# A change to a kernel

A Trainium2 kernel in raw Bass. Each change is traced through the code before it is run; then its result is given, and at the end why.

## The inputs

From the reference program:

~~~python
D_MODEL = 1024
BATCH = 1
SEQ = 256
DEPTH = 1
ROPE_THETA = 10000.0
NORM_EPS = 1e-6
Q_BLOCK = 128
MLA_HEADS = 8
MLA_NOPE_DIM = 64
MLA_ROPE_DIM = 32
MLA_QK_DIM = MLA_NOPE_DIM + MLA_ROPE_DIM
MLA_V_DIM = 64
MLA_Q_LORA = 768
MLA_KV_LORA = 256
MLA_WIDTH = MLA_HEADS * MLA_V_DIM
DIFF_HEADS = 4
DIFF_HEAD_DIM = 64
DIFF_V_DIM = 2 * DIFF_HEAD_DIM
DIFF_WIDTH = DIFF_HEADS * DIFF_V_DIM
N_BRANCHES = 2
IN_WIDTH = MLA_Q_LORA + MLA_KV_LORA + MLA_ROPE_DIM + 3 * DIFF_WIDTH + N_BRANCHES * D_MODEL
N_EXPERTS = 32
TOP_K = 4
D_EXPERT = D_MODEL
SWIGLU_ALPHA = 1.702
SWIGLU_LIMIT = 7.0
kernel_name = 'hybrid_mla_diffattn_gated_moe'
~~~

The reference program's inputs, by name, type and shape:

~~~text
x: float32 [1, 256, 1024]
attn_norm: float32 [1, 1024]
w_in: float32 [1, 1024, 4640]
mla_q_lat_norm: float32 [1, 768]
mla_kv_lat_norm: float32 [1, 256]
mla_w_uq: float32 [1, 768, 768]
mla_w_ukv: float32 [1, 256, 1024]
mla_q_norm: float32 [1, 96]
mla_k_norm: float32 [1, 96]
diff_q_norm: float32 [1, 64]
diff_k_norm: float32 [1, 64]
diff_lambda_q1: float32 [1, 64]
diff_lambda_k1: float32 [1, 64]
diff_lambda_q2: float32 [1, 64]
diff_lambda_k2: float32 [1, 64]
diff_subln: float32 [1, 128]
w_branch_mla: float32 [1, 512, 1024]
w_branch_diff: float32 [1, 512, 1024]
w_out: float32 [1, 1024, 1024]
ffn_norm: float32 [1, 1024]
w_router: float32 [1, 1024, 32]
b_router: float32 [1, 32]
w_mlp1: float32 [1, 32, 1024, 2048]
b_mlp1: float32 [1, 32, 2048]
w_mlp2: float32 [1, 32, 1024, 1024]
b_mlp2: float32 [1, 32, 1024]
~~~

## The kernel

This version passes the check below. Parts that the changes do not touch are left out, as marked.

~~~python
import math
from contextlib import ExitStack
import numpy as np
import concourse.bass as bass
from concourse import mybir
F32 = mybir.dt.float32
F32R = mybir.dt.float32r
I32 = mybir.dt.int32
ALU = mybir.AluOpType
ACT = mybir.ActivationFunctionType
AX = mybir.AxisListType
P = 128
SEQ, D = 256, 1024
NM = SEQ // P
KD = D // P
EPS = 1e-6
HA, NOPE, ROPE_A, VA = 8, 64, 32, 64
# ... lines 18 to 20 left out
HD, DD = 4, 64
SUB, DV = 2 * HD, 2 * DD
WA, WD = HA * VA, HD * DV
# ... lines 24 to 27 left out
ROUNDS = SEQ // SLOTS
# ... lines 29 to 32 left out
O_DQ = Q_LORA + KV_LORA + ROPE_A
O_DK, O_DV, O_GATE = O_DQ + WD, O_DQ + 2 * WD, O_DQ + 3 * WD
KVW = KV_LORA + ROPE_A
HALF = 512
RING, SLOT = 12, 2048
HEAD_RING = 8
BUFFERS = RING - 1 - HEAD_RING
HEAD_HOMES, HI_HOMES = (0, 1, 2, 3, 6, 7, 8, 9), (4, 5, 10)
DOUBLE, QUAD = 2 * SLOT, 4 * SLOT
EXTRA = 2
WIDE = RING // 2 + EXTRA
QUADS = WIDE // 2
ONCE = (46, 47, 59)
WIDE_FROM = 22
FRONT_PAIRS = 5
UP_HALVED = (6, 7)
# ... lines 49 to 55 stand in the diff
CYCLE = 2 * JOB_CHUNKS
FRONT, LAST = FRONT_PAIRS * JOB_CHUNKS, (PAIRS - FRONT_PAIRS) // 2
assert CYCLE % WIDE == 0 and ONCE[2] == FRONT - 1 and FRONT_PAIRS + 2 * LAST + 1 == PAIRS
BIG = 1e30
QKA_ORDER = (0, 4, 1, 5, 2, 6, 3, 7)
SENTINEL = 3e38
FAR = 1024.0
def head_chunks():
    out = []
    for c0, n in ((O_Q, Q_LORA // 2), (O_Q + Q_LORA // 2, Q_LORA // 2), (O_KV, KVW), (O_DQ, WD), (O_DK, WD)):
        out += [("w_in", k, KD // 2, c0, n) for k in (0, KD // 2)]
    out += [("w_uq", k, 2, 0, HA * QK_A) for k in range(0, KQ, 2)]
    out += [("w_ukv", 0, KKV, 0, HA * (NOPE + VA))]
    out += [("w_in", k, KD // 2, O_DV, WD) for k in (0, KD // 2)]
    for g in range(2 * D // HALF):
        out += [("w_in", k, KD // 2, O_GATE + g * HALF, HALF) for k in (0, KD // 2)]
    out += [("w_bd", 0, WD // P, h * HALF, HALF) for h in range(2)]
# ... lines 73 to 75 left out
HEAD = head_chunks()
# ... lines 77 to 113 left out
HEAD_AT = [P * sum(nk * cols for _, _, nk, _, cols in HEAD[:n]) for n in range(NHEAD)]
def chunk_index(matrix, k, c0):
    return next(n for n, (w, k0, nk, c, _) in enumerate(HEAD) if (w, c) == (matrix, c0) and k0 <= k < k0 + nk)
def build(nc, x, x_turned, g_turned, q_lat_norm, kv_lat_norm, b1, b2, head_w, expert_q, last_q, rows, out):
    ctx = ExitStack()
    with ctx:
        def sb(name, cols, dt=F32, parts=P):
            return ctx.enter_context(nc.sbuf_tensor(name, [parts, cols], dt))
        sems = {}
        def sem(name):
            if name not in sems:
                sems[name] = ctx.enter_context(nc.semaphore(name))
            return sems[name]
        with nc.sbuf_tensor("ring_s", [P, RING * SLOT], F32R) as ring_s, \
             nc.sbuf_tensor("feat_s", [P, KD * SEQ], F32R) as feat_s, \
# ... lines 129 to 133 left out
        feat_r = sb("feat_r", KD * SEQ)
# ... lines 135 to 141 left out
        qkT_r = sb("qkT_r", 2 * HA * SEQ)
# ... lines 143 to 146 left out
        partial = late_r[:, DOUBLE + 3 * HALF - SEQ:]
# ... lines 148 to 151 left out
        acc = v3(acc_r[:], NM)
# ... lines 153 to 165 left out
        o_b = qkd_r[:, 0:NM * WD].rearrange("p (m h d) -> p m h d", m=NM, h=HD)
# ... lines 167 to 183 left out
        ident, before, ones = sb("ident", P), sb("before", P), sb("ones", P)
# ... lines 185 to 191 left out
        ssq = sb("ssq", 64)
        rstd = sb("rstd", 64)
# ... lines 194 to 203 left out
        weightT = sb("weightT", SEQ, parts=2 * E)
        fullest = sb("fullest", 2)
        fullest_i = sb("fullest_i", 1, I32)
# ... lines 207 to 209 left out
        ring_used = sem("ring_used")
# ... lines 211 to 214 left out
        def head_slot(n, cols=SLOT):
            s = HEAD_HOMES[n % HEAD_RING]
            return ring[:, s * SLOT:s * SLOT + cols]
# ... lines 218 to 222 left out
        def split_views(n):
            _, _, nk, _, cols = HEAD[n]
            lo = HEAD_HOMES[n % HEAD_RING] * SLOT
            lo = ring_s[:, lo:lo + nk * cols]
            if n == NHEAD - 2:
                return tok_s[:, 0:nk * cols], lo
            hi = HI_HOMES[(n if n < NHEAD - 2 else n - 2) % BUFFERS] * SLOT
            return ring_s[:, hi:hi + nk * cols], lo
# ... lines 231 to 236 left out
        def weights_at(t):
            return (2 * t if t < HD else t + HD) % 4
# ... lines 239 to 246 left out
        def _(sp):
            for n, (_, _, nk, _, cols) in enumerate(HEAD):
                src = head_w[HEAD_AT[n]:HEAD_AT[n] + P * nk * cols].rearrange("(p n) -> p n", p=P)
                if n < 2:
                    for q in range(2):
                        c = slice(q * 2 * SEQ, (q + 1) * 2 * SEQ)
                        if n == 0:
                            sp.dma_start(tok_r[:, c], x_turned[:, c]).then_inc(sem(f"xT_landed{q}"), 16)
                        c = slice(q * 2 * cols, (q + 1) * 2 * cols)
                        sp.dma_start(head_slot(n, nk * cols)[:, c], src[:, c])\
                          .then_inc(head_landed[n] if q else sem(f"first_landed{n}"), 16)
                    if n == 0:
                        sp.dma_start(tok_r[:, 4 * SEQ:], x_turned[:, 4 * SEQ:]).then_inc(sem("xT_landed2"), 16)
                    continue
                if 4 <= n < 4 + NM:
                    sp.dma_start(acc[:, n - 4], x[(n - 4) * P:(n - 3) * P, :]).then_inc(sem(f"x_landed{n - 4}"), 16)
# ... lines 263 to 269 left out
                sp.dma_start(head_slot(n, nk * cols), src).then_inc(head_landed[n % HEAD_RING], 16)
# ... lines 271 to 276 left out
            for n in firsts:
                place, s_ = ring_place(n), slot_of(n)
                if in_quad(n):
# ... lines 280 to 285 left out
                    continue
# ... lines 287 to 292 left out
                elif s_ == 0:
                    sp.wait_ge(sem("valued"), HD + HA // 2)
# ... lines 295 to 330 left out
            for u, (q, part) in enumerate(UNITS):
                c = KD + u // 2
                home = end_home(c)[:, u % 2 * SLOT:(u % 2 + 1) * SLOT]
                if u % 2 == 0:
                    sp.wait_ge(ring_used, NHEAD + FRONT + CYCLE * LAST + c - WIDE + 1)
                if u < len(UNITS) - 1:
                    sp.dma_start(home, last_q[q, part]).then_inc(unit_landed[u], 16)
                else:
                    for a in range(2):
                        cols = slice(a * SLOT // 2, (a + 1) * SLOT // 2)
                        sp.dma_start(home[:, cols], last_q[q, part, :, cols]).then_inc(unit_landed[u + a], 16)
            sp.wait_ge(sem("counted"), 1)
            most = sp.value_load(fullest_i[0:1, 0:1], min_val=0, max_val=SEQ)
# ... lines 344 to 350 stand in the diff
                    sp.sem_inc(landed[end_slot(c)], 16)
                with sp.Fori(1, ROUNDS) as r:
                    with sp.If(most > r * SLOTS):
                        with sp.Fori(0, PAIRS // 2) as j:
                            load_pair(1, 2 * j, r * (PAIRS // 2) + j - (FRONT_PAIRS + 1) // 2)
                            load_pair(0, 2 * j + 1, r * (PAIRS // 2) + j - FRONT_PAIRS // 2)
                        sp.wait_ge(sem("rounds_added"), r)
                        for m in range(NM):
                            sp.dma_start(out[m * P:(m + 1) * P, :], acc[:, m]).then_inc(sem("stored"), 16)
                        sp.wait_ge(sem("stored"), 16 * STORES + 16 * NM * r)
                        sp.sem_inc(sem("round_steps"), 1)
        @block.gpsimd
        def _(pool):
# ... lines 364 to 425 left out
            for m in range(NM):
                pool.wait_ge(sem("qka_inverted"), m + 1)
                pool.wait_ge(sem("qka_scaled"), 3 * m + 3)
                for h in range(0, 2 * HA, HA // 2):
                    r = rstd[:, 8 + 16 * m + h:8 + 16 * m + h + HA // 2]
# ... lines 431 to 437 left out
        def _(pe):
            def turn(dst, src, rows=P):
                return pe.transpose(dst, src, ident[0:rows, 0:rows])
            def split_part(banks, n, ks, ms=range(NM)):
                name, k0, nk, _, cols = HEAD[n]
                i = SPLIT.index(n)
                first = 4 if name == "w_ba" else 0
                kmax = KD if name in ("w_in", "w_out") else 4
                pe.wait_ge(sem("lo_ready"), 2 * i - (0 if ks[-1] >= k0 + nk // 2 else 1))
                hi, lo = (v3(v, nk) for v in split_views(n))
                for m in ms:
                    for k in ks:
                        for left, right in ((0, hi), (0, lo), (1, hi)):
                            mm = pe.matmul(banks[m][:, 0:cols], featT[left][:, first + k, m * P:(m + 1) * P], right[:, k - k0, :],
# ... lines 452 to 468 left out
            def project(u, c0):
                i = chunk_index("w_in", 0, c0)
                split_product(unit(u), (i, i + 1))
            def first_part(n, ks, hi_sem, hi_count, lo_sem, lo_count):
                banks, cols = unit(0), HEAD[n][4]
# ... lines 474 to 476 left out
                for left, right in ((0, hi), (1, hi), (0, lo)):
# ... lines 478 to 481 left out
                    for k in ks:
                        for m in range(NM):
                            mm = pe.matmul(banks[m][:, 0:cols], featT[left][:, k, m * P:(m + 1) * P],
# ... lines 485 to 538 left out
            def diff_scores(i):
                if i:
                    pe.wait_ge(sem("scored"), 2 * i)
                for m in range(NM):
                    for a in range(2):
# ... lines 544 to 547 left out
                        if m == NM - 1:
                            mm.then_inc(sem("scores"), 1)
            def scores(s):
                pe.wait_ge(sem("scored"), s - 1)
                for m in range(NM):
                    q = qkaT[0:QK_A, s - SUB, m * P:(m + 1) * P]
                    k = qkaT[0:QK_A, HA + s - SUB, 0:(m + 1) * P]
                    mm = pe.matmul(bank[s % 2][:, m * P:(2 * m + 1) * P], q, k, start=(m == 0), stop=True,
                                   skip_group_check=True)
                mm.then_inc(sem("scores"), 1)
            def probs_turn(t):
                if t == 0:
                    pe.wait_ge(sem("unit_copied"), 2 * 14)
                pe.wait_ge(sem("combined"), NM * (t + 1))
                if t >= 2:
                    pe.wait_ge(sem("probsT_copied"), t - 1)
                for i in range(3):
                    mm = turn(bank[2 + t % 2][:, i * P:(i + 1) * P], scored[:, weights_at(t), i * P:(i + 1) * P])
                mm.then_inc(sem("probs_turned"), 1)
# ... lines 567 to 578 left out
            def pair_values(i):
                pe.wait_ge(sem("probsT_copied"), HD + 2 * i + 2)
                if i >= 2:
                    pe.wait_ge(sem("headed"), HD + i - 1)
                b = bank[4 + i % 2]
                for kt, c in ((0, slice(0, SEQ)), (1, slice(P, SEQ))):
                    for e in range(2):
                        mm = pe.matmul(b[e * VA:(e + 1) * VA, c], va[:, kt, 2 * i + e, :],
                                       probsT[:, e, 0:2 * P] if kt == 0 else probsT[:, e, 2 * P:3 * P],
                                       start=(kt == 0), stop=(kt == 1), skip_group_check=True)
                mm.then_inc(sem("valued"), 1)
            def gate_part(s, m, ks=(0, 1)):
                g, q = s // 4, s % 4
                n = chunk_index("w_in", 0, O_GATE + g * HALF) + q // 2
                if q == 0 and g == 3:
                    pe.wait_ge(sem("gates_copied"), 2 * g - 1 + m)
                elif q == 0 and m == 0 and g >= 1:
                    pe.wait_ge(sem("gates_copied"), 2 * g)
                mm = split_part((bank[6], bank[7]), n, tuple(2 * q + k for k in ks), (m,))
                if q == 3 and m == 0 and g == 2:
                    mm.then_inc(sem("gate_half"), 1)
            HEADS = SUB + HA
            def o_b_turn(m):
                pe.wait_ge(sem("ob_ready"), m + 1)
                pe.wait_ge(sem("scored"), HEADS - 1 + m)
                for i in range(HD):
                    mm = turn(bank[m][:, i * P:(i + 1) * P], o_b[:, m, i, :])
                mm.then_inc(sem("o_turned"), 1)
            n0 = chunk_index("w_in", 0, O_DV)
# ... lines 608 to 611 left out
            gate_part(0, 0)
            gate_part(0, 1)
            diff_scores(1)
            gate_part(1, 0)
            probs_turn(0)
            gate_part(1, 1)
            values(0)
            gate_part(2, 0)
            gate_part(2, 1)
            gate_part(3, 0)
            probs_turn(1)
            gate_part(3, 1)
            values(1)
            diff_scores(2)
            gate_part(4, 0)
            gate_part(4, 1)
            diff_scores(3)
            gate_part(5, 0)
            gate_part(5, 1)
            probs_turn(2)
            gate_part(6, 0)
            values(2)
            gate_part(6, 1)
            gate_part(7, 0)
            probs_turn(3)
            gate_part(7, 1)
            values(3)
            pe.wait_ge(sem("qka_ready"), 4 * NM)
            pe.wait_ge(sem("scored"), SUB)
            for p_, i in enumerate(QKA_ORDER):
                if p_ in (4, 5):
                    pe.wait_ge(sem("headed"), HD - 5 + p_)
                elif p_ >= 6:
                    pe.wait_ge(sem("gates_copied"), p_ - 3)
                for a in range(2):
                    for m in range(NM):
                        mm = turn(bank[p_][0:QK_A, (2 * a + m) * P:(2 * a + m + 1) * P], qka[:, m, 2 * i + a, :])
# ... lines 649 to 670 stand in the diff
            for m in range(NM):
                pe.wait_ge(sem("gates_copied"), 7 + m)
                pe.wait_ge(sem("featT_ready"), 1 + m)
                split_part((bank[6], bank[7]), chunk_index("w_bd", 0, 0), range(HD), (m,))
            pe.wait_ge(sem("headed"), HD + HA // 2)
            split_product((bank[4], bank[5]), (chunk_index("w_bd", 0, HALF),))
            pe.wait_ge(sem("featT_ready"), 4)
            def turn_half(src, h, done, ready):
                for m in range(NM):
                    pe.wait_ge(ready, 2 * h + m + 1)
# ... lines 681 to 684 left out
            split_product((bank[0], bank[1]), (chunk_index("w_ba", 0, 0),))
            split_part((bank[2], bank[3]), chunk_index("w_ba", 0, HALF), range(HD), (0,))
            turn_half(merged, 0, sem("merged_turned"), sem("merged_ready"))
            split_part((bank[2], bank[3]), chunk_index("w_ba", 0, HALF), range(HD), (1,))
            n = chunk_index("w_out", 0, 0)
# ... lines 690 to 696 left out
            def h_turn(h, m):
                pe.wait_ge(sem("h_ready"), 2 * h + m + 1)
                for i in range(4):
                    k = 4 * h + i
                    mm = turn(bank[4 + 2 * h + m][:, i * P:(i + 1) * P], acc[:, m, k * P:(k + 1) * P])
# ... lines 702 to 732 left out
            def last_quarter(chunk, ks, a):
                pe.wait_ge(sem("lo_ready"), 2 * SPLIT.index(chunk))
                hi, lo = (v3(v, HEAD[chunk][2]) for v in split_views(chunk))
                cols = slice(a * HALF // 2, (a + 1) * HALF // 2)
                for k in ks:
                    for left, right in ((0, hi), (0, lo), (1, hi)):
                        mm = pe.matmul(bank[1 if a else 3][:, 0:HALF // 2], featT[left][:, k, P:], right[:, k - HEAD[chunk][1], cols],
# ... lines 740 to 750 left out
            part_logits(0, slice(0, SEQ))
# ... lines 752 to 763 left out
            for a in range(2):
                pe.wait_ge(sem("h_ready"), 4 + a)
                for i in range(2):
                    k = 4 + 2 * a + i
                    mm = turn(bank[7 - a][:, i * P:(i + 1) * P], acc[:, 1, k * P:(k + 1) * P])
                mm.then_inc(sem("t_turned"), 1)
            pe.wait_ge(sem("tT_copied"), 5)
            part_logits(1, slice(P, SEQ)).then_inc(sem("partials"), 1)
# ... lines 772 to 788 left out
            def weights_turn():
                pe.wait_ge(sem("placed"), NM + 2 * NM * (ROUNDS - 1) + 1)
                for m in range(NM):
                    mm = turn(bank[2][0:2 * E, SEQ + m * P:SEQ + (m + 1) * P], weight_v[:, m, 0:2 * E])
# ... lines 793 to 954 left out
                            weights_turn()
                        if ahead:
                            pe.wait_ge(sem("onehot_ready"), j + 2)
                            gather(0)
                if ahead:
                    pe.wait_ge(sem("acc_added"), 4 * j + 2)
                    start_u(0, j + 1)
                if first:
                    pe.wait_ge(sem("counted"), 1)
                scatter(1, j, second)
# ... lines 965 to 975 stand in the diff
                with pe.Fori(1, ROUNDS) as r:
                    with pe.If(most > r * SLOTS):
                        with pe.Fori(0, PAIRS // 2) as j:
                            pair(1, r * (PAIRS // 2) + j - (FRONT_PAIRS + 1) // 2, ahead=False)
                            pair(0, r * (PAIRS // 2) + j - FRONT_PAIRS // 2, ahead=False)
        @block.scalar
        def _(act):
            act.dma_start(g_col[:], g_turned).then_inc(sem("gain_landed"), 16)
            def x_hi(k):
                act.activation(featT[0][:, k], xT_raw[:, k], ACT.Copy, scale=g_col[:, k:k + 1]).then_inc(sem("x_hi"), 1)
            def x_square(m):
                act.wait_ge(sem(f"x_landed{m}"), 16)
                act.activation(qkd_r[:, m * D:(m + 1) * D], acc[:, m], ACT.Square, accum_out=ssq[:, m:m + 1])\
                   .then_inc(sem("x_squared"), 1)
            def chunk_hi(n, halves=1):
# ... lines 991 to 996 left out
                _, _, nk, _, cols = HEAD[n]
                for a in range(halves):
                    c = slice(a * nk * cols // halves, (a + 1) * nk * cols // halves)
                    ins = act.copy(split_views(n)[0][:, c], head_slot(n, nk * cols)[:, c])
# ... lines 1001 to 1004 left out
            def split_hi(i, halves=1):
                chunk_hi(SPLIT[i], halves)
            act.wait_ge(sem("const_set"), 8)
            act.activation(ssq[:, 63:64], eps[:], ACT.Copy)
# ... lines 1009 to 1033 left out
            split_hi(2, 2)
            split_hi(3)
            x_square(0)
            x_square(1)
            split_hi(4)
            act.wait_ge(sem("x_squared"), NM)
            act.activation(ssq[:, 0:NM], ssq[:, 0:NM], ACT.Sqrt, bias=eps[:], scale=1.0 / D).then_inc(sem("x_norm_steps"), 1)
            act.wait_ge(sem("x_norm_steps"), 2)
            def project_copy(u, m, dst, n):
                act.activation(dst, bank[2 * (u % 4) + m][:, 0:n], ACT.Copy, scale=rstd[:, m:m + 1])\
                   .then_inc(sem("unit_copied"), 1)
            for u, c0 in enumerate((O_Q, O_Q + Q_LORA // 2, O_KV)):
                if u:
                    split_hi(2 * u + 3)
                act.wait_ge(ring_used, chunk_index("w_in", 4, c0) + 1)
# ... lines 1049 to 1053 left out
                if u:
                    split_hi(2 * u + 4)
            act.wait_ge(sem("unit_copied"), 6)
            for m in range(NM):
                act.activation(xn[:, m, 0:Q_LORA], qlat[:, m], ACT.Square, accum_out=ssq[:, 4 + m:5 + m])\
                   .then_inc(sem("lat_squared"), 1)
                act.activation(xn[:, m, Q_LORA:], kvlat[:, m, 0:KV_LORA], ACT.Square, accum_out=ssq[:, 6 + m:7 + m])\
                   .then_inc(sem("lat_squared"), 1)
            act.wait_ge(sem("lat_squared"), 4)
            act.activation(ssq[:, 4:6], ssq[:, 4:6], ACT.Sqrt, bias=eps[:], scale=1.0 / Q_LORA).then_inc(sem("lat_rooted"), 1)
            act.activation(ssq[:, 6:8], ssq[:, 6:8], ACT.Sqrt, bias=eps[:], scale=1.0 / KV_LORA).then_inc(sem("lat_rooted"), 1)
            split_hi(9)
# ... lines 1066 to 1070 left out
            def qkd_root(h, m):
                r = slice(8 + 16 * m + 8 * h, 16 + 16 * m + 8 * h)
                act.wait_ge(sem("qkd_summed"), 2 * h + m + 1)
                act.activation(ssq[:, r], ssq[:, r], ACT.Sqrt, bias=eps[:], scale=1.0 / DD).then_inc(sem("qkd_rooted"), 1)
            act.wait_ge(ring_used, chunk_index("w_in", 4, O_DQ) + 1)
# ... lines 1076 to 1088 left out
            act.wait_ge(ring_used, chunk_index("w_in", 4, O_DK) + 1)
# ... lines 1090 to 1097 left out
            act.wait_ge(ring_used, chunk_index("w_uq", 4, 0) + 1)
# ... lines 1099 to 1102 left out
            split_hi(10)
            split_hi(11)
            act.wait_ge(ring_used, chunk_index("w_ukv", 0, 0) + 1)
# ... lines 1106 to 1113 left out
            split_hi(12)
# ... lines 1115 to 1123 left out
            split_hi(13)
            act.wait_ge(sem("qka_summed"), NM)
            for m in range(NM):
                act.activation(rstd[:, 16 * m + 8:16 * m + 24], ssq[:, 16 * m + 8:16 * m + 24], ACT.Sqrt, bias=eps[:],
# ... lines 1128 to 1130 left out
            HEADS = SUB + HA
            def oT_copy(i):
                act.wait_ge(sem("o_turned"), i + 1)
                act.wait_ge(ring_used, chunk_index("w_bd", 0, 0) - 1)
                act.wait_ge(sem("sub_gain_scaled"), 1)
                act.activation(featT[0][:, 0:4, i * P:(i + 1) * P], v3(bank[i][:], 4), ACT.Copy, scale=sub_gain)\
                   .then_inc(sem("featT_hi"), 1)
            def oaT_hi(h):
                act.wait_ge(sem("headed"), HD + 2 * h + 2)
                act.wait_ge(ring_used, chunk_index("w_bd", 0, 0))
                act.copy(featT[0][:, 4 + 2 * h:6 + 2 * h, :], o_aT[:, 2 * h:2 * h + 2, :]).then_inc(sem("featT_hi"), 1)
            def exps(s):
                act.wait_ge(sem("maxed"), 2 * (s + 1))
                for m in range(NM):
                    c = slice(0, P) if m == 0 else slice(P, 3 * P)
                    act.activation(scored[:, s % 4, c], scored[:, s % 4, c], ACT.Exp, bias=nmax[:, 2 * s + m:2 * s + m + 1],
                                   accum_out=sums[:, 2 * s + m:2 * s + m + 1]).then_inc(sem("exped"), 1)
            def probsT_copy(t):
                act.wait_ge(sem("probs_turned"), t + 1)
                if t >= 2:
                    act.wait_ge(sem("valued"), t - 1 if t < HD + 2 else HD + (t - HD) // 2)
                act.copy(probsT[:, t % 2], bank[2 + t % 2][:, 0:3 * P]).then_inc(sem("probsT_copied"), 1)
            def gate_copy(g, m):
                act.activation(gates[:, m, g * HALF:(g + 1) * HALF], bank[6 + m][:], ACT.Copy,
                               scale=rstd[:, m:m + 1]).then_inc(sem("gates_copied"), 1)
            def gates_copy(g):
                act.wait_ge(sem("qka_scaled"), 3 * NM)
                act.wait_ge(ring_used, chunk_index("w_in", 4, O_GATE + g * HALF) + 1)
                for m in range(NM):
                    gate_copy(g, m)
            act.wait_ge(sem("lat_ready"), 4)
            exps(0)
            exps(1)
            act.wait_ge(ring_used, chunk_index("w_in", 4, O_DV) + 1)
            for m in range(NM):
                project_copy(13, m, dv[:, m], WD)
            split_hi(14)
            probsT_copy(0)
            exps(2)
            exps(3)
            split_hi(15)
            probsT_copy(1)
            gates_copy(0)
            split_hi(16)
            exps(4)
            exps(5)
            probsT_copy(2)
            exps(6)
            exps(7)
            split_hi(17)
            probsT_copy(3)
            gates_copy(1)
            for p_ in range(0, HA, 2):
                i = QKA_ORDER[p_]
                act.wait_ge(sem("qka_turned"), p_ + 1)
                act.copy(qkaT[0:QK_A, 2 * i:2 * i + 2, :], v3(bank[p_][0:QK_A, :], 2)).then_inc(sem("qkaT_copied0"), 1)
# ... lines 1187 to 1223 stand in the diff
            act.wait_ge(sem("o_turned"), 2)
            load_expert_chunk(act, NHEAD + ONCE[2], ONCE[2] % JOB_CHUNKS, ONCE[2] // JOB_CHUNKS)
            split_hi(22)
            act.wait_ge(sem("gates_copied"), 8)
            for m in range(NM):
                act.activation(gates[:, m], gates[:, m], ACT.Sigmoid).then_inc(sem("gates_ready"), 1)
            oaT_hi(0)
            oaT_hi(1)
            split_hi(23)
            split_hi(24)
            split_hi(25)
# ... lines 1235 to 1241 left out
            split_hi(26)
            split_hi(27, 2)
            def tT_copy(i):
                h, m = i // 2, i % 2
                act.wait_ge(sem("t_turned"), i + 1)
                if i == 1:
                    act.wait_ge(ring_used, chunk_index("w_out", 0, HALF) + 1)
                act.copy(tT[:, 4 * h:4 * h + 4, m * P:(m + 1) * P], v3(bank[4 + i][:], 4)).then_inc(sem("tT_copied"), 1)
            def last_tT_copy(a):
# ... lines 1251 to 1253 left out
                else:
                    act.wait_ge(ring_used, chunk_index("w_out", 4, HALF) + 1)
                act.copy(tT[:, 4 + 2 * a:6 + 2 * a, P:], v3(bank[7 - a][:, 0:HALF // 2], 2)).then_inc(sem("tT_copied"), 1)
            def last_square(a):
                act.wait_ge(sem("h_ready"), 4 + a)
                act.wait_ge(sem("h_squared"), 3 + a)
                act.activation(spare[:, NM * P:NM * P + HALF // 2], acc[:, 1, HALF + a * HALF // 2:HALF + (a + 1) * HALF // 2],
                               ACT.Square, accum_out=ssq[:, 53:54] if a else ssq[:, 60:61]).then_inc(sem("h_squared"), 1)
            def h_square(h, m):
# ... lines 1263 to 1265 left out
                act.activation(spare[:, NM * P:NM * P + HALF], acc[:, m, h * HALF:(h + 1) * HALF],
                               ACT.Square, accum_out=ssq[:, 50 + 2 * h + m:51 + 2 * h + m]).then_inc(sem("h_squared"), 1)
            def h_root(m):
                act.wait_ge(sem("h_squared"), 3 + 2 * m)
                act.wait_ge(sem("h_biased"), 1 + m)
                act.activation(ssq[:, 54 + m:55 + m], ssq[:, 52 + m:53 + m], ACT.Sqrt, bias=ssq[:, 56 + m:57 + m],
                               scale=1.0 / D).then_inc(sem("h_rooted"), 1)
            def t_scale(m):
# ... lines 1274 to 1276 left out
                act.activation(t_sb[:, m], acc[:, m], ACT.Copy, scale=rstd[:, 54 + m:55 + m]).then_inc(sem("t_scaled"), 1)
# ... lines 1278 to 1294 left out
            def pair(j, first=False, second=False, end=False):
# ... lines 1296 to 1306 left out
                act.copy(gatedT, bank[2][:, 0:SEQ]).then_inc(sem("gatedT_copied"), 1)
                if second:
                    act.copy(weightT[:], bank[2][0:2 * E, SEQ:]).then_inc(sem("weightT_steps"), 1)
# ... lines 1310 to 1328 left out
            most = act.value_load(fullest_i[0:1, 0:1], min_val=0, max_val=SEQ)
            with act.If(most > SLOTS):
                act.sem_inc(sem("y_copied0"), 1)
                with act.Fori(1, ROUNDS) as r:
                    with act.If(most > r * SLOTS):
# ... lines 1334 to 1336 left out
        def _(dve):
            chain = [0]
            def link(ins):
                chain[0] += 1
                ins.then_inc(sem("dve_chain"), 1)
                dve.wait_ge(sem("dve_chain"), chain[0])
            tt, ts, stt = dve.tensor_tensor, dve.tensor_scalar, dve.scalar_tensor_tensor
            dve.memset(logit_v[:, :, E:], -SENTINEL).then_inc(sem("sentinels"), 1)
            def split_lo(i, halves=(0, 1)):
                n = SPLIT[i]
                _, _, nk, _, cols = HEAD[n]
                hi, lo = split_views(n)
                if i in (1, 2, 27) and halves == (0,):
                    dve.wait_ge(sem("first_hi"), (1, 2, 27).index(i) + KD // 2 + 1)
                else:
                    dve.wait_ge(sem("hi_ready"), n)
                for a in halves:
                    c = slice(a * nk * cols // 2, (a + 1) * nk * cols // 2)
                    tt(lo[:, c], head_slot(n, nk * cols)[:, c], hi[:, c], ALU.subtract).then_inc(sem("lo_ready"), 1)
# ... lines 1356 to 1374 left out
            for q in range(2):
                x_lo(KD // 2 + 2 * q)
                x_lo(KD // 2 + 2 * q + 1)
                split_lo(1, (q,))
            split_lo(2, (0,))
            split_lo(2, (1,))
            for i in range(3, 9):
                if i == 5:
                    dve.wait_ge(sem("x_norm_steps"), 1)
                    dve.reciprocal(rstd[:, 0:NM], ssq[:, 0:NM]).then_inc(sem("x_norm_steps"), 1)
                split_lo(i)
            dve.wait_ge(sem("small_landed"), 16)
            link(tt(scratch_m[:, 0:2 * DD], lam_in[:, 0:2 * DD], lam_in[:, 2 * DD:], ALU.mult))
# ... lines 1388 to 1390 left out
            link(dve.reciprocal(rstd[:, 4:8], ssq[:, 4:8]))
            for m in range(NM):
                stt(qlat[:, m], qlat[:, m], rstd[:, 4 + m:5 + m], g_qlat, ALU.mult, ALU.mult).then_inc(sem("lat_ready"), 1)
                stt(kvlat[:, m, 0:KV_LORA], kvlat[:, m, 0:KV_LORA], rstd[:, 6 + m:7 + m], g_kvlat, ALU.mult, ALU.mult)\
                    .then_inc(sem("lat_ready"), 1)
            def up_lo(i):
                n = UP[i]
                _, _, nk, _, cols = HEAD[n]
                hi, lo = split_views(n)
                dve.wait_ge(sem("hi_ready"), n)
                tt(lo, head_slot(n, nk * cols), hi, ALU.subtract).then_inc(sem("up_ready"), 1)
# ... lines 1402 to 1406 left out
            def qkd_sum(h, m):
                dve.wait_ge(sem("qkd_squared"), 2 * h + m + 1)
                dve.tensor_reduce(ssq[:, 8 + 16 * m + 8 * h:16 + 16 * m + 8 * h],
                                  v3(tok_r[:, (2 * h + m) * WD:(2 * h + m + 1) * WD], SUB), AX.X, ALU.add)\
                   .then_inc(sem("qkd_summed"), 1)
            def qkd_rotate(h, m):
# ... lines 1413 to 1416 left out
                link(dve.reciprocal(rstd[:, r], ssq[:, r]))
                link(tt(qk, qk, rstd[:, r].unsqueeze(2).broadcast_to([P, SUB, DD]), ALU.mult))
# ... lines 1419 to 1427 left out
            split_lo(9)
# ... lines 1429 to 1444 left out
            for i in range(10, 13):
                split_lo(i)
            for m in range(NM):
                dve.wait_ge(sem("qka_squared"), m + 1)
                dve.tensor_reduce(ssq[:, 8 + 16 * m:24 + 16 * m], v3(squares[m], 2 * HA), AX.X, ALU.add)\
                   .then_inc(sem("qka_summed"), 1)
            def scale_mask(s):
                dve.wait_ge(sem("scores"), s + 1)
                if s >= 4:
                    before_t = (s - 4) // 2 if s - 4 < SUB else s - 4 - HD
                    dve.wait_ge(sem("probs_turned"), before_t + 1)
                scale = DD ** -0.5 if s < SUB else QK_A ** -0.5
                stt(scored[:, s % 4], bank[s % 2][:, 0:3 * P], scale, mask, ALU.mult, ALU.add).then_inc(sem("scored"), 1)
                dve.wait_ge(sem("scored"), s + 1)
                for m in range(NM):
                    c = slice(0, P) if m == 0 else slice(P, 3 * P)
                    dve.tensor_reduce(nmax[:, 2 * s + m:2 * s + m + 1], scored[:, s % 4, c], AX.X, ALU.max, negate=True)\
                       .then_inc(sem("maxed"), 1)
            def combine(i):
# ... lines 1464 to 1467 left out
                link(dve.reciprocal(r, sums[:, 2 * s:2 * s + 4]))
                link(stt(by, sums[:, 2 * s:2 * s + 2], lam[:, 5:6], by, ALU.mult, ALU.mult))
# ... lines 1470 to 1478 left out
            def probs_scale(s):
                dve.wait_ge(sem("exped"), 2 * (s + 1))
                link(dve.reciprocal(rsum[:, 2 * s:2 * s + 2], sums[:, 2 * s:2 * s + 2]))
                for m in range(NM):
                    c = slice(0, P) if m == 0 else slice(P, 3 * P)
                    ts(scored[:, s % 4, c], scored[:, s % 4, c], rsum[:, 2 * s + m:2 * s + m + 1], None, ALU.mult)\
                        .then_inc(sem("combined"), 1)
            def pair_out(i):
                dve.wait_ge(sem("valued"), HD + i + 1)
                dve.tensor_copy(o_aT[:, i, :], bank[4 + i % 2][:, 0:SEQ]).then_inc(sem("headed"), 1)
            def qka_invert(m):
                dve.wait_ge(sem("qka_rooted"), m + 1)
                r = rstd[:, 8 + 16 * m:24 + 16 * m]
                dve.reciprocal(r, r).then_inc(sem("qka_inverted"), 1)
            scale_mask(0)
            for m in range(NM):
                qka_invert(m)
            scale_mask(1)
            dve.wait_ge(sem("lambda_steps"), 2)
            link(tt(lam[:, 4:5], lam[:, 3:4], lam[:, 2:3], ALU.subtract))
            link(ts(lam[:, 5:6], lam[:, 4:5], -LAMBDA_INIT, None, ALU.add))
            combine(0)
            split_lo(13, (0,))
            split_lo(13, (1,))
            scale_mask(2)
            scale_mask(3)
            split_lo(14, (0,))
            diff_out(0)
            combine(1)
            split_lo(14, (1,))
            split_lo(15, (0,))
            split_lo(15, (1,))
            diff_out(1)
            scale_mask(4)
            scale_mask(5)
            split_lo(16, (0,))
            combine(2)
            scale_mask(6)
            scale_mask(7)
            split_lo(16, (1,))
            combine(3)
            diff_out(2)
            split_lo(17, (0,))
            split_lo(17, (1,))
            diff_out(3)
            for p_ in range(1, HA, 2):
                i = QKA_ORDER[p_]
                dve.wait_ge(sem("qka_turned"), p_ + 1)
                dve.tensor_copy(qkaT[0:QK_A, 2 * i:2 * i + 2, :], v3(bank[p_][0:QK_A, :], 2)).then_inc(sem("qkaT_copied1"), 1)
            ts(sub_gain, sub_gain, 1.0 - LAMBDA_INIT, None, ALU.mult).then_inc(sem("sub_gain_scaled"), 1)
            def ob_scale(m):
                r = rstd[:, 40 + HD * m:40 + HD * (m + 1)].unsqueeze(2).broadcast_to([P, HD, DV])
                tt(o_b[:, m], o_b[:, m], r, ALU.mult).then_inc(sem("ob_ready"), 1)
            def oT_lo(m):
                dve.wait_ge(sem("featT_hi"), m + 1)
# ... lines 1534 to 1566 stand in the diff
                for m in range(NM):
                    g = gates[:, m, g0 + h * HALF:g0 + (h + 1) * HALF]
                    tt(g, bank[b0 + m][:], g, ALU.mult).then_inc(sem("branch_gated"), 1)
            for h in range(2):
                dve.wait_ge(sem("featT_hi"), 3 + h)
                k = slice(4 + 2 * h, 6 + 2 * h)
                tt(featT[1][:, k, :], o_aT[:, 2 * h:2 * h + 2, :], featT[0][:, k, :], ALU.subtract)\
                    .then_inc(sem("featT_ready"), 1)
            dve.wait_ge(sem("gates_ready"), NM)
            gate("w_bd", 0, D, 6)
            split_lo(23)
            gate("w_bd", 1, D, 4)
            split_lo(24)
            for h in range(2):
# ... lines 1581 to 1586 left out
                if h == 1:
                    split_lo(25)
                for m in range(NM):
                    turned_lo(2 * h + m, 4 * h, m, 4 + 2 * h + m, 4)
            split_lo(26)
            split_lo(27, (0,))
            split_lo(27, (1,))
            dve.wait_ge(sem("merged_turned"), 4)
            def h_add(h, m):
                c = slice(h * HALF, (h + 1) * HALF)
                tt(acc[:, m, c], bank[2 * h + m][:], acc[:, m, c], ALU.add).then_inc(sem("h_ready"), 1)
            dve.wait_ge(ring_used, chunk_index("w_out", 4, 0) + 1)
# ... lines 1599 to 1603 left out
            ts(ssq[:, 56:58], ssq[:, 50:52], 1.0 / D, EPS, ALU.mult, ALU.add).then_inc(sem("h_biased"), 1)
            dve.wait_ge(sem("h_first"), 1)
            h_add(1, 0)
            def h_invert(m):
                dve.wait_ge(sem("h_rooted"), m + 1)
                dve.reciprocal(rstd[:, 54 + m:55 + m], ssq[:, 54 + m:55 + m]).then_inc(sem("h_inverted"), 1)
# ... lines 1610 to 1614 left out
            def choose(m):
# ... lines 1616 to 1618 left out
                stt(logit_v[:, m, 0:E], bank[5][:, m * E:(m + 1) * E], rstd[:, 54 + m:55 + m], b_rt,
                    ALU.mult, ALU.add).then_inc(sem("logits_read"), 1)
                dve.wait_ge(sem("logits_read"), m + 1)
                link(dve.max(t8[m], logit_v[:, m]))
                link(dve.memset(t8[m][:, TOP_K:8], -SENTINEL))
                link(dve.match_replace(marked_v[:, m], t8[m], logit_v[:, m], SENTINEL))
# ... lines 1625 to 1645 left out
            for a in range(2):
# ... lines 1647 to 1649 left out
                else:
                    dve.wait_ge(ring_used, chunk_index("w_out", 4, HALF) + 1)
                tt(acc[:, 1, c], bank[1 if a else 3][:, 0:HALF // 2], acc[:, 1, c], ALU.add).then_inc(sem("h_ready"), 1)
            dve.wait_ge(sem("h_squared"), 4)
            stt(ssq[:, 57:58], ssq[:, 60:61], 1.0 / D, ssq[:, 57:58], ALU.mult, ALU.add).then_inc(sem("h_biased"), 1)
# ... lines 1655 to 1664 left out
            for m in range(NM):
                dve.wait_ge(sem("router_exped"), m + 1)
                link(tt(expd_v[:, m], expd_v[:, m], chosen_v[:, m], ALU.mult))
                link(dve.tensor_reduce(gsum[:, m:m + 1], expd_v[:, m], AX.X, ALU.add))
                link(dve.reciprocal(grec[:, m:m + 1], gsum[:, m:m + 1]))
# ... lines 1670 to 1676 left out
            def pair(j, first=False, ahead=True, again=False, end=False):
# ... lines 1678 to 1705 left out
                if first:
                    dve.wait_ge(sem("counts"), 1)
                    link(dve.tensor_reduce(fullest[:, 0:1], bank[3][:, 0:E], AX.X, ALU.max))
                    dve.tensor_copy(fullest_i[:], fullest[:, 0:1]).then_inc(sem("counted"), 1)
                if ahead:
                    xT_copy(j + 1, 0)
                if end:
                    for q in range(4):
                        for m in range(NM):
                            dve.wait_ge(sem("quarter_scattered"), NM * q + m + 1)
                            a = acc[:, m, q * QUARTER:(q + 1) * QUARTER]
                            tt(a, bank[SCATTER_BANKS[q][m]][:, 0:QUARTER], a, ALU.add).then_inc(sem("quarter_added"), 1)
                    return
                for i in range(2 * NM):
# ... lines 1720 to 1724 left out
                    a = acc[:, m, h * HALF:(h + 1) * HALF]
                    tt(a, bank[i][:], a, ALU.add).then_inc(sem("acc_added"), 1)
            pair(0, first=True)
            dve.memset(place_v[:, :, ROUNDS * E:], 0.0).then_inc(sem("placed"), 1)
            for m in range(NM):
                for r in range(1, ROUNDS):
                    ts(place_v[:, m, r * E:(r + 1) * E], place_v[:, m, 0:E], -float(SLOTS * r), None, ALU.add)\
                        .then_inc(sem("placed"), 1)
                    dve.tensor_copy(weight_v[:, m, r * E:(r + 1) * E], weight_v[:, m, 0:E]).then_inc(sem("placed"), 1)
            dve.wait_ge(sem("placed"), NM + 2 * NM * (ROUNDS - 1) + 1)
            with dve.Fori(1, PAIRS - 1) as j:
                pair(j)
            pair(PAIRS - 1, ahead=False, end=True)
# ... lines 1738 to 1743 stand in the diff
                    with dve.If(most > r * SLOTS):
                        dve.wait_ge(sem("stored"), 16 * STORES + 16 * NM * (r - 1))
                        dve.sem_inc(sem("round_steps"), 1)
                        with dve.Fori(0, PAIRS) as p_:
                            pair(r * PAIRS + p_, ahead=False, again=True)
                        dve.wait_ge(sem("acc_added"), 4 * PAIRS * (r + 1))
                        dve.sem_inc(sem("rounds_added"), 1)
TABLES = 5 + 17
ROW_PARTS = (NM * (ROPE_A + DD), 2 * DD, 2 * QK_A, 4 * DD, DV, E, KD * E, KD)
def rope_tables():
    cols = []
    for dim in (ROPE_A, DD):
        inv = (1.0 / (np.float32(10000.0) ** (np.arange(0, dim, 2, dtype=np.float32) / np.float32(dim)))).astype(np.float32)
        ang = np.arange(SEQ, dtype=np.float32)[:, None] * inv[None, :]
        cols += [np.cos(ang).astype(np.float32), np.sin(ang).astype(np.float32)]
    tabs = np.concatenate(cols, axis=1)
    return np.ascontiguousarray(tabs.reshape(NM, P, -1).transpose(1, 0, 2).reshape(P, -1))
def head_weights(by_name):
    parts = []
    for name, k0, nk, c0, cols in HEAD:
        block = by_name[name][k0 * P:(k0 + nk) * P, c0:c0 + cols]
        parts.append(block.reshape(nk, P, cols).transpose(1, 0, 2).reshape(-1))
# ... lines 1766 to 1782 left out
def kernel(**inputs):
# ... lines 1784 to 1787 left out
    laid = {"x": a["x"],
            "x_turned": np.ascontiguousarray(a["x"].reshape(SEQ, KD, P).transpose(2, 1, 0)).reshape(P, KD * SEQ),
            "g_turned": np.ascontiguousarray(np.concatenate([a["attn_norm"], a["diff_subln"]]).reshape(KD + 1, P).T)}
    laid |= {name: a[name] for name in ("mla_q_lat_norm", "mla_kv_lat_norm", "b_mlp1", "b_mlp2")}
    laid["head_w"] = head_weights({"w_in": a["w_in"], "w_uq": a["mla_w_uq"], "w_ukv": a["mla_w_ukv"],
                                   "w_bd": a["w_branch_diff"], "w_ba": a["w_branch_mla"], "w_out": a["w_out"]})
# ... lines 1794 to 1800 left out
    out = nc.dram_tensor("out_h", [SEQ, D], F32, kind="ExternalOutput").ap()
    build(nc, *args, out)
    r = _run(nc, [arrays], core_ids=[0])
    return r.results[0]["out_h"].reshape(1, SEQ, D)
~~~

## The check

Each version is built for the chip and then run in the instruction-level simulator with its race detector on. The run must end, and the outputs must be finite and agree with the reference within bounds. A version can fail by a data race, a semaphore race, a deadlock, NaN or inf, wrong values, a read of memory that it has not written, or a refusal by the build. The simulator fills memory that was never written with NaN and refuses most reads of bytes that still belong to an earlier tile.

## Change 1, to the kernel above

~~~diff
--- before.py
+++ after.py
@@ -49,7 +49,7 @@
 QUARTER = HALF // 2
 UNITS = ((0, 0), (1, 0), (0, 1), (1, 1), (2, 0), (2, 1), (3, 0), (3, 1))
 Y_BANKS, SCATTER_BANKS = (4, 5, 6, 7), ((0, 1), (2, 3), (0, 1), (4, 5))
-STORES = 6
+EARLY_STORES, STORES = 4, 2
 WARM = 11
 FIRST_PARTS, FIRST_BANKS = (range(2), range(2, 6), range(6, KD)), (6, 7, 5)
 JOB_CHUNKS = 3 * KD // 2
@@ -344,7 +344,9 @@
             for q, cols in ((1, slice(0, HALF)), (2, slice(HALF, HALF + QUARTER)), (3, slice(HALF + QUARTER, D))):
                 for m in range(NM):
                     sp.wait_ge(sem("quarter_added"), NM * q + m + 1)
-                    sp.dma_start(out[m * P:(m + 1) * P, cols], acc[:, m, cols]).then_inc(sem("stored"), 16)
+                    sp.dma_start(out[m * P:(m + 1) * P, cols], acc[:, m, cols])\
+                      .then_inc(sem("stored" if q == 3 else "early_stored"), 16)
+            sp.wait_ge(sem("early_stored"), 16 * EARLY_STORES)
             sp.wait_ge(sem("stored"), 16 * STORES)
             with sp.If(most > SLOTS):
                 for c in range(KD, JOB_CHUNKS, 2):
@@ -649,22 +651,27 @@
                 mm.then_inc(sem("qka_turned"), 1)
             for half in range(2):
                 pe.wait_ge(sem(f"qkaT_copied{half}"), 1)
-            for s in range(SUB, HEADS):
+            for s in range(SUB, HEADS, 2):
                 if s == SUB:
                     scores(s)
-                if s < HEADS - 1:
                     scores(s + 1)
-                if s == SUB:
                     for half in range(2):
                         pe.wait_ge(sem(f"qkaT_copied{half}"), HA // 2)
-                gate_part(s, 0)
+                    gate_part(s, 0)
+                if s < HEADS - 2:
+                    scores(s + 2)
+                    scores(s + 3)
                 if s > SUB:
-                    probs_turn(s - 1 - HD)
-                gate_part(s, 1, (0,) if s == HEADS - 1 else (0, 1))
-                if s > SUB and (s - SUB) % 2 == 0:
-                    pair_values((s - SUB) // 2 - 1)
+                    gate_part(s, 0)
+                gate_part(s, 1)
+                gate_part(s + 1, 0)
+                probs_turn(s - HD)
+                probs_turn(s + 1 - HD)
+                if s < HEADS - 2:
+                    gate_part(s + 1, 1)
+                    pair_values((s - SUB) // 2)
+            gate_part(HEADS - 1, 1, (0,))
             o_b_turn(0)
-            probs_turn(HD + HA - 1)
             gate_part(HEADS - 1, 1, (1,))
             o_b_turn(1)
             pair_values(HA // 2 - 1)
@@ -965,11 +972,12 @@
             pair(0, None, first=True)
             for i in range(1, FRONT_PAIRS):
                 pair(i, None, second=(i == FRONT_PAIRS - 1))
+            most = pe.value_load(fullest_i[0:1, 0:1], min_val=0, max_val=SEQ)
             with pe.Fori(0, LAST) as j:
                 pair(0, j)
                 pair(1, j)
             pair(0, LAST, ahead=False, end=True)
-            most = pe.value_load(fullest_i[0:1, 0:1], min_val=0, max_val=SEQ)
+            pe.wait_ge(sem("early_stored"), 16 * EARLY_STORES)
             with pe.If(most > SLOTS):
                 pe.sem_inc(sem("scattered"), 2 * NM)
                 pe.wait_ge(sem("quarter_added"), 4 * NM)
@@ -1187,37 +1195,41 @@
             act.dma_start(b1_sb, b1).then_inc(sem("b1_landed"), 16)
             for a, part in enumerate(b2_sb):
                 act.dma_start(part, b2[a]).then_inc(sem("b2_landed"), 16)
-            for s in range(SUB, HEADS + 1):
+            for s in range(SUB, HEADS, 2):
                 t = s - HD
-                if s >= HEADS - 1:
-                    probsT_copy(t - 1)
-                    if s == HEADS:
-                        act.wait_ge(ring_used, chunk_index("w_bd", 0, 0))
-                    gate_copy(HEADS // 4 - 1, s - HEADS + 1)
-                    oT_copy(s - HEADS + 1)
-                    continue
-                if s == SUB + 3:
-                    act.wait_ge(sem("gate_half"), 1)
-                    gate_copy(s // 4, 0)
                 if s == SUB:
                     exps(s)
-                else:
-                    probsT_copy(t - 1)
-                exps(s + 1)
-                if s == SUB + 3:
-                    act.wait_ge(ring_used, chunk_index("w_in", 4, O_GATE + s // 4 * HALF) + 1)
-                    gate_copy(s // 4, 1)
-                if s == SUB + 6:
+                    exps(s + 1)
+                if s < HEADS - 2:
+                    exps(s + 2)
+                    exps(s + 3)
+                if s == HEADS - 4:
                     act.wait_ge(sem("ob_summed"), NM)
                     act.activation(ssq[:, 40:40 + 2 * HD], ssq[:, 40:40 + 2 * HD], ACT.Sqrt, bias=eps[:],
                                    scale=1.0 / DV).then_inc(sem("ob_norm_steps"), 1)
-                if s % 2 == 0:
+                if s == HEADS - 2:
                     split_hi(14 + s // 2)
-                if s == SUB + 1:
+                probsT_copy(t)
+                probsT_copy(t + 1)
+                if s == SUB:
+                    split_hi(14 + s // 2)
                     act.wait_ge(sem("headed"), HD)
                     for m in range(NM):
                         act.activation(tok_r[:, m * WD:(m + 1) * WD], o_b[:, m].rearrange("p a b -> p (a b)"),
                                        ACT.Square).then_inc(sem("ob_squared"), 1)
+                if s == SUB + 2:
+                    act.wait_ge(sem("gate_half"), 1)
+                    gate_copy(2, 0)
+                    act.wait_ge(ring_used, chunk_index("w_in", 4, O_GATE + 2 * HALF) + 1)
+                    gate_copy(2, 1)
+                if SUB < s < HEADS - 2:
+                    split_hi(14 + s // 2)
+                if s == HEADS - 2:
+                    oT_copy(0)
+                    gate_copy(HEADS // 4 - 1, 0)
+                    oT_copy(1)
+                    act.wait_ge(ring_used, chunk_index("w_bd", 0, 0))
+                    gate_copy(HEADS // 4 - 1, 1)
             act.wait_ge(sem("scores"), SUB + HA)
             load_expert_chunk(act, NHEAD + ONCE[1], ONCE[1] % JOB_CHUNKS, ONCE[1] // JOB_CHUNKS)
             act.wait_ge(sem("valued"), HD + HA // 2)
@@ -1534,33 +1546,36 @@
                 c = slice(m * P, (m + 1) * P)
                 stt(featT[1][:, 0:4, c], v3(bank[m][:], 4), sub_gain, featT[0][:, 0:4, c], ALU.mult, ALU.subtract)\
                     .then_inc(sem("featT_ready"), 1)
-            for s in range(SUB, SUB + HA + 1):
+            for s in range(SUB, SUB + HA, 2):
                 if s == SUB:
-                    scale_mask(s)
-                if s < SUB + HA - 1:
-                    scale_mask(s + 1)
-                if s == SUB + HA - 1:
-                    dve.wait_ge(sem("ob_norm_steps"), 1)
-                    link(dve.reciprocal(rstd[:, 40:48], ssq[:, 40:48]))
-                    ob_scale(0)
-                    ob_scale(1)
-                if s == SUB + HA:
-                    oT_lo(0)
-                if s > SUB:
-                    split_lo(14 + (s - 1) // 2, ((s - 1) % 2,))
-                if s == SUB + HA:
-                    oT_lo(1)
-                if s == SUB:
-                    probs_scale(s)
-                if s < SUB + HA - 1:
-                    probs_scale(s + 1)
+                    for h in range(2):
+                        scale_mask(s + h)
+                    for h in range(2):
+                        probs_scale(s + h)
+                if s < SUB + HA - 2:
+                    for h in range(2, 4):
+                        scale_mask(s + h)
+                    for h in range(2, 4):
+                        if s > SUB:
+                            split_lo(13 + s // 2, (h - 2,))
+                        probs_scale(s + h)
                 if s == SUB + 2:
                     for m in range(NM):
                         dve.wait_ge(sem("ob_squared"), m + 1)
                         dve.tensor_reduce(ssq[:, 40 + HD * m:40 + HD * (m + 1)], v3(tok_r[:, m * WD:(m + 1) * WD], HD),
                                           AX.X, ALU.add).then_inc(sem("ob_summed"), 1)
-                if s > SUB and (s - SUB) % 2 == 0:
+                if s > SUB:
                     pair_out((s - SUB) // 2 - 1)
+                if s == SUB + HA - 2:
+                    dve.wait_ge(sem("ob_norm_steps"), 1)
+                    link(dve.reciprocal(rstd[:, 40:48], ssq[:, 40:48]))
+                    ob_scale(0)
+                    ob_scale(1)
+            split_lo(20)
+            split_lo(21)
+            oT_lo(0)
+            oT_lo(1)
+            pair_out(HA // 2 - 1)
             split_lo(22)
             def gate(name, h, g0, b0):
                 dve.wait_ge(ring_used, chunk_index(name, 0, h * HALF) + 1)
@@ -1738,6 +1753,7 @@
             dve.wait_ge(sem("quarter_added"), 4 * NM)
             most = dve.value_load(fullest_i[0:1, 0:1], min_val=0, max_val=SEQ)
             with dve.If(most > SLOTS):
+                dve.wait_ge(sem("early_stored"), 16 * EARLY_STORES)
                 dve.sem_inc(sem("acc_added"), 2 * NM)
                 dve.sem_inc(sem("y_copied1"), 1)
                 with dve.Fori(1, ROUNDS) as r:
~~~

### Trace

1. The hunks in order.
- Constants: `STORES = 6` becomes `EARLY_STORES, STORES = 4, 2`.
- SP tail: the output stores for q 1 and 2 increment a new semaphore `early_stored`, and those for q 3 increment `stored`. One wait is added.
- PE attention loop: heads are taken in pairs. It touches banks 0/1 (`scores`), 2/3 (`probs_turn`), 4/5 (`pair_values`), 6/7 (`gate_part`), and then `o_b_turn` in banks 0/1.
- PE tail: `value_load` moves ahead of the `Fori`, and a wait on `early_stored` follows the last pair.
- ACT loop: `exps`, `probsT_copy`, `split_hi` 18 to 21, the gate copies and `oT_copy` are reordered.
- DVE loop: `scale_mask`, `probs_scale`, `split_lo` 18 to 21, `pair_out`, `ob_scale` and `oT_lo` are reordered.
- DVE tail: a wait on `early_stored` inside the `If`.

2. Chunk numbers. `head_chunks` gives w_in 0-9, w_uq 10-12, w_ukv 13, O_DV 14-15, gates 16-23 and w_bd 24-25. Taking SPLIT as HEAD without the four UP chunks, the gates are splits 12-19, w_bd is 20-21, and the last is 27, which agrees with `split_hi(27, 2)`. So `gate_part` 8-9 uses split 16, 10-11 uses 17, 12-13 uses 18, and 14-15 uses 19.

3. Work done exactly once?
- PE scores: 8, 9, 10, 11 at s=8, then 12, 13 at s=10, and 14, 15 at s=12.
- `probs_turn(s - HD)` and its successor give 4 to 11.
- `pair_values` gives 0, 1, 2 in the loop and 3 after it.
- Gate parts 8 to 15 each get m=0 and m=1, with (15,1) divided in two after the loop.
- ACT: exps 8-11, 12-13, 14-15. Copies 4 to 11. `split_hi(14 + s // 2)` gives 18, 19, 20, 21.
- DVE: masks and scales 8 to 15. `split_lo(13 + s // 2, ...)` gives 18 at s=10 and 19 at s=12, then 20 and 21. `pair_out` gives 0, 1, 2 and 3.

Every count closes.

4. First trip, PE against DVE and ACT.
- `scores(8)` and `scores(9)` use heads 0 and 1. QKA_ORDER begins 0, 4, so one copy of each half supplies both q and k and frees banks 0 and 1. All other copies are awaited before `gate_part(8, 0)`.
- That part needs `gates_copied` 4, met by `gates_copy(1)`, and split 16, which DVE finished before the loop.
- `scores(10)` waits `scored` 9 and `scores(11)` waits 10. DVE supplies both without any later PE work.
- Could DVE stop in `probs_scale(8)` before `scale_mask(10)`? It needs `exped` 18, and ACT runs `exps(8)` first.
- `scale_mask(10)` and `(11)` need `probs_turned` 4, already reached. ACT then runs exps 10 and 11 ahead of `probsT_copy(4)`, so `probs_scale(11)` finishes.
- PE turns 4 and 5 need `combined` 10 and 12. `pair_values(0)` needs `probsT_copied` 6, met by ACT's copies 4 and 5.

5. Middle trip, s=10.
- PE `scores(12)` and `(13)` need `scored` 11 and 12, both present. DVE `scale_mask(12)` overwrites slot 0, where head 8 lay. `before_t` is 4, so it waits `probs_turned` 5, the turn of head 8. Mask 13 waits 6.
- DVE then waits for hi of split 18, which ACT made before its `ob_squared` work. `headed` 4 came from `diff_out(3)`.
- ACT exps 12 and 13 follow the masks. Its copies 6 and 7 need `probs_turned` 7 and 8 and `valued` 5. `pair_values(0)` precedes both turns on PE.
- `gate_half` comes from `gate_part(11, 0)`, before `probs_turn(6)`. `ring_used` 22 needs `gate_part(11, 1)`, which PE reaches after turn 7. Turn 7 needs only `combined` 16 and `probsT_copied` 6. No cycle.

6. Does any gate part wait for a split placed behind a mask that needs later scores? `gate_part(12, 0)` needs `lo_ready` 35, from `split_lo(18, (0,))`. DVE reaches that after mask 13, whose scores PE issued at s=10. `gate_part(13, 0)` needs 36. Split half 1 follows `probs_scale(12)`, which needs `exps(12)`. `gate_part(14, 0)` needs 37, from split 19 after mask 15, with `scores(15)` issued at s=12. hi of split 19 is made by ACT at the end of its s=10 trip, before exps 14. The order closes.

7. Late trips.
- At s=12, PE turns 8 and 9 need `combined` 18 and 20 and `probsT_copied` 7 and 8. `pair_values(2)` reuses bank 4 and needs `headed` 5, from `pair_out(0)`, which DVE issues at s=10 after `valued` 5.
- ACT waits `ob_summed` 2, from DVE at s=10, before copies 8 and 9. The sums need only `ob_squared` from ACT at s=8.
- At s=14, turns 10 and 11 need `combined` 22 and 24, from scales 14 and 15. ACT first runs `split_hi(21)`, chunk 25. The hi home is shared with chunk 22 (mod 3), freed by `gate_part(13, 1)`, which PE passed at s=12. `chunk_hi`'s own wait lines are left out, but the resource is free on this order.
- Copies 10 and 11 need `valued` 7, given by `pair_values(2)`.

8. PSUM reuse.
- Banks 2/3: `probs_turn(t)` waits `probsT_copied` t-1, so the copy of t-2 is over even though turns now run in pairs.
- probsT halves: copy 8 waits `valued` 6 and copy 9 waits 6, both meaning `pair_values(1)` has read.
- Bank 5: `pair_values(3)` waits `headed` 6.
- Banks 6/7: (12,0) waits `gates_copied` 5 and (12,1) waits 6.
- The Trainium skill's PSUM page makes any two engines in one bank and quadrant a collision. Each handover above carries a semaphore.

9. The tail of attention.
- ACT now runs `oT_copy(0)` before `gate_copy(3, 0)`. Is bank 6 complete? The copy follows `o_turned` 1, and `o_b_turn(0)` is issued after `gate_part(15, 0)`. The Trainium skill's TensorE page says matmuls complete in program order. Bank 7 is guarded by `ring_used` 24.
- `oT_copy(0)` writes featT k 0-3 while `gate_part(15, 1, (1,))` still reads featT. That part reads k 6 and 7 only. The guard `chunk_index("w_bd", 0, 0) - 1` is 23, so chunk 22, the last reader of k 0-3, is over.
- `o_b_turn(0)` needs `ob_ready` 1. DVE reaches `ob_scale` after `pair_out(2)` (`valued` 7) and `ob_norm_steps`, both earlier work. Bank 0 needs `scored` 15.
- DVE splits 20 and 21 need hi 24 and 25, which ACT made before its `oT_copy`. `oT_lo` then waits `featT_hi`.
- `pair_out(3)` needs `valued` 8. PE issues `pair_values(3)` after `o_b_turn(1)`, and it waits for copy 11 and `headed` 6 only. w_bd part 0 waits `gates_copied` 7 and 8, in the order ACT gives.

10. Same-engine hazards in DVE's new order. `probs_scale` links its reciprocal before the scale, `scale_mask` waits `scored` before the max, and the ob reciprocal is linked before `ob_scale`. The ob square read of `o_b` precedes `ob_scale` through `ob_squared`, `ob_summed` and `ob_norm_steps`.

11. Stores. q 1 and q 2 make four DMAs, 64 counts in `early_stored`; q 3 makes two, 32 in `stored`. The DMA page warns that partial counts prove nothing. All first waits ask the full 64 or 32. SP's round wait uses `16 * STORES + 16 * NM * r` and DVE's `16 * STORES + 16 * NM * (r - 1)`, whose base follows to 32. DVE waits for both before rewriting `acc`.

12. PE waits `early_stored` 64 after its end pair. The SP stores need `quarter_added`, which needs only PE work already issued. No cycle. The early `value_load` follows `pe.wait_ge(sem("counted"), 1)` in `pair(0, None, first=True)`, and `fullest_i` has one printed writer. The value is only used after the loop, and SP already keeps such a value across its loops. One semaphore is added. The total cannot be formed from the printed lines.

13. Weighing. No cycle, missing wait or changed value appears. The riskiest new access is `scale_mask(12)` rewriting slot 0 ahead of the paired turns, closed by `dve.wait_ge(sem("probs_turned"), before_t + 1)`. What remains is SP or `chunk_hi` waits in omitted lines. The forecast is that the version passes.

Verdict before the run: it passes the check (chance of passing: 88 in 100).

### Result

The version passed the check.

## Why change 1 passed

A near version failed with a semaphore race:

~~~text
SemaphoreRace: PE (I-3241) waits for semaphore $138 stored >= 64, which can be met by SP (I-373) (incremented it to 16), SP (I-375) (incremented it to 32), SP (I-377) (incremented it to 48), SP (I-379) (incremented it to 64) and also by SP (I-377) (incremented it to 48), SP (I-379) (incremented it to 64), SP (I-381) (incremented it to 80), SP (I-383) (incremented it to 96): on hardware the wait may pass after either.
~~~

From that version to this one:

~~~diff
--- before.py
+++ after.py
@@ -50,5 +50,5 @@
 UNITS = ((0, 0), (1, 0), (0, 1), (1, 1), (2, 0), (2, 1), (3, 0), (3, 1))
 Y_BANKS, SCATTER_BANKS = (4, 5, 6, 7), ((0, 1), (2, 3), (0, 1), (4, 5))
-STORES = 6
+EARLY_STORES, STORES = 4, 2
 WARM = 11
 FIRST_PARTS, FIRST_BANKS = (range(2), range(2, 6), range(6, KD)), (6, 7, 5)
@@ -345,5 +345,7 @@
                 for m in range(NM):
                     sp.wait_ge(sem("quarter_added"), NM * q + m + 1)
-                    sp.dma_start(out[m * P:(m + 1) * P, cols], acc[:, m, cols]).then_inc(sem("stored"), 16)
+                    sp.dma_start(out[m * P:(m + 1) * P, cols], acc[:, m, cols])\
+                      .then_inc(sem("stored" if q == 3 else "early_stored"), 16)
+            sp.wait_ge(sem("early_stored"), 16 * EARLY_STORES)
             sp.wait_ge(sem("stored"), 16 * STORES)
             with sp.If(most > SLOTS):
@@ -976,5 +978,5 @@
                 pair(1, j)
             pair(0, LAST, ahead=False, end=True)
-            pe.wait_ge(sem("stored"), 16 * (STORES - NM))
+            pe.wait_ge(sem("early_stored"), 16 * EARLY_STORES)
             with pe.If(most > SLOTS):
                 pe.sem_inc(sem("scattered"), 2 * NM)
@@ -1752,4 +1754,5 @@
             most = dve.value_load(fullest_i[0:1, 0:1], min_val=0, max_val=SEQ)
             with dve.If(most > SLOTS):
+                dve.wait_ge(sem("early_stored"), 16 * EARLY_STORES)
                 dve.sem_inc(sem("acc_added"), 2 * NM)
                 dve.sem_inc(sem("y_copied1"), 1)
~~~

The place most likely to break was the partial wait on output stores. Six stores leave SP: four for q 1 and 2, two for q 3, each adding 16.

In the near version all six fed `stored`, so the total was 96, while PE ran `pe.wait_ge(sem("stored"), 16 * (STORES - NM))`, which is 64. The message names two sets of four that reach 64: I-373, 375, 377, 379, or I-377, 379, 381, 383. In the second set the first two stores need not have landed.

The rule stands in the message and in the Trainium skill's DMA page: completion is not FIFO per issuing engine, and DMAs in flight that share a semaphore can fill each other's counts.

Here `.then_inc(sem("stored" if q == 3 else "early_stored"), 16)` splits them. `early_stored` ends at 64 and `stored` starts at 32, so `16 * EARLY_STORES` and `16 * STORES` each ask for every increment then possible.

The split leaves DVE's first round wait, `stored` >= 32, counting only the q 3 stores. The added `dve.wait_ge(sem("early_stored"), 16 * EARLY_STORES)` covers the other columns of `acc` before that engine adds to them again. A version without it was not run.

On a chip. No chip run of this version is shown, and a pass in the simulator leaves that open.

The trace in hindsight. The forecast was right. Step 11 decided it: 64 and 32 are full totals, and DVE waits for both; step 12 showed that PE's new wait closes no cycle. Step 13 ranked another access as riskiest, `scale_mask(12)`, whose guard does hold.

Step 9 is false in one place: of `gate_part(15, 1, (1,))` it says "That part reads k 6 and 7 only". With q = 3, `tuple(2 * q + k for k in ks)` gives k 7 alone; k 6 belongs to the `(0,)` part. The featT argument stands.

Step 2 guessed SPLIT, and the split-to-chunk numbers of steps 5 to 7 and 9 rest on it. Step 7 left `chunk_hi`'s wait unseen. The pass settles, for the simulator, that wait and the semaphore total left open in step 12.

To carry over. When a change adds a wait for only some of several DMAs in flight that share a semaphore, list every subset that reaches the count. If the semaphore is split, recheck each older wait that used to cover all of them.
